# A change to a kernel

A Trainium2 kernel in Tile for eight cores. Each change is traced through the code before it is run; then its result is given, and at the end why.

## The inputs

From the reference program:

~~~python
D_MODEL = 1024
BATCH = 1
SEQ = 512
DEPTH = 1
FOX_HEADS = 8
FOX_HEAD_DIM = 64
FOX_WIDTH = FOX_HEADS * FOX_HEAD_DIM
Q_BLOCK = 128
SSD_HEADS = 8
SSD_HEAD_DIM = 64
SSD_WIDTH = SSD_HEADS * SSD_HEAD_DIM
SSD_GROUPS = 2
SSD_STATE = 64
SSD_CONV = 4
SSD_CHUNK = 128
SSD_CONV_DIM = SSD_WIDTH + 2 * SSD_GROUPS * SSD_STATE
S5_GROUP = 16
S5_WIDTH = 512
S5_GROUPS = S5_WIDTH // S5_GROUP
S5_STATE = 64
D_FF = 2816
FFN_CONV = 3
N_BRANCH = 3
BRANCH_WIDTH = 512
ALPHA = (2 * DEPTH) ** 0.25
BETA = (8 * DEPTH) ** -0.25
LN_EPS = 1e-5
RMS_EPS = 1e-5
D_IN_PROJ = 3 * FOX_WIDTH + FOX_HEADS + SSD_WIDTH + SSD_CONV_DIM + SSD_HEADS + S5_WIDTH + N_BRANCH * D_MODEL
kernel_name = "fox_ssd_s5_gated_hybrid_deepnorm"
_first_inputs = setup_float32
_narrow_inputs = setup_float32
~~~

The reference program's inputs, by name, type and shape, before any split over the cores:

~~~text
x: bfloat16 [1, 512, 1024]
w_in: bfloat16 [1, 1024, 6416]
fox_f_bias: bfloat16 [1, 8]
ssd_conv_w: bfloat16 [1, 4, 768]
ssd_conv_b: bfloat16 [1, 768]
ssd_dt_bias: bfloat16 [1, 8]
ssd_a_log: bfloat16 [1, 8]
ssd_d: bfloat16 [1, 8]
ssd_norm_w: bfloat16 [1, 512]
s5_a_re: bfloat16 [1, 32, 64]
s5_a_im: bfloat16 [1, 32, 64]
s5_b_re: bfloat16 [1, 32, 64, 16]
s5_b_im: bfloat16 [1, 32, 64, 16]
s5_c_re: bfloat16 [1, 32, 16, 64]
s5_c_im: bfloat16 [1, 32, 16, 64]
s5_log_step: bfloat16 [1, 32]
s5_d: bfloat16 [1, 512]
s5_w_glu: bfloat16 [1, 512, 512]
s5_b_glu: bfloat16 [1, 512]
w_branch: bfloat16 [1, 3, 512, 1024]
b_gate: bfloat16 [1, 3, 1024]
w_out: bfloat16 [1, 1024, 1024]
ln1_g: bfloat16 [1, 1024]
ln1_b: bfloat16 [1, 1024]
ffn_w_up: bfloat16 [1, 1024, 5632]
ffn_conv_w: bfloat16 [1, 3, 5632]
ffn_conv_b: bfloat16 [1, 5632]
ffn_w_down: bfloat16 [1, 2816, 1024]
ln2_g: bfloat16 [1, 1024]
ln2_b: bfloat16 [1, 1024]
~~~

## The kernel

This version passes the check below. Parts that the changes do not touch are left out, as marked.

~~~python
import math
import ml_dtypes
import numpy as np
import concourse.bass as bass
from concourse import mybir
from concourse.kernels.custom_comms.operand import get_peer_info
from concourse.libnrt import PhysicalAddress, logical_to_physical_core_id
F32 = mybir.dt.float32
BF = mybir.dt.bfloat16
A = mybir.AluOpType
AF = mybir.ActivationFunctionType
AX = mybir.AxisListType
ALL8 = ("core_a", "core_b", "hbm")
GROUPS = [list(range(8))]
O_Q, O_K, O_V, O_F, O_Z, O_X, O_DT, O_U, O_G = 0, 512, 1024, 1536, 1544, 2056, 2824, 2832, 3344
DFF = 2816
ALPHA = 2.0 ** 0.25
MAGIC = 12582912.0
def input_shard_spec():
    return {
        "fox_f_bias": (None, ALL8),
        "ssd_dt_bias": (None, ALL8),
        "ssd_a_log": (None, ALL8),
        "ssd_d": (None, ALL8),
        "s5_a_re": (None, ALL8, None),
        "s5_a_im": (None, ALL8, None),
        "s5_b_re": (None, ALL8, None, None),
        "s5_b_im": (None, ALL8, None, None),
        "s5_c_re": (None, ALL8, None, None),
        "s5_c_im": (None, ALL8, None, None),
        "s5_log_step": (None, ALL8),
        "s5_d": (None, ALL8),
    }
def _to_first(pa, first):
    at = [PhysicalAddress.from_phys(logical_to_physical_core_id(first + r, pa.node_id), node_id=pa.node_id) for r in range(8)]
    return [get_peer_info(a, at[0]) for a in at]
def _const_table():
    p = np.arange(128)
    ident = np.eye(128, dtype=np.float32)
    mask_t = np.where(p[None, :] < p[:, None], -1e30, 0.0)
    mask_q = np.where(p[None, :] > p[:, None], 1e30, 0.0)
    half = np.where((p[:, None] // 64) == (p[None, :] // 64), 1.0, 0.0)[:, ::64]
    dvec = np.tile(np.arange(9), (128, 1))
    cvec = np.tile(np.arange(64), (128, 1))
    sgn = np.where(p < 64, 1.0, -1.0)[:, None]
    gmask = np.stack([(p % 64 // 16 == g) for g in range(4)], 1)
    cols = [ident, mask_t, mask_q, dvec, cvec, sgn, -sgn, gmask, half]
    offs, o = [], 0
    for c in cols:
        offs.append((o, o + c.shape[1]))
        o += c.shape[1]
    return np.concatenate(cols, 1).astype(ml_dtypes.bfloat16), offs
def kernel(tc, ins, outs):
    nc = tc.nc
    V, S, G, T, Y = nc.vector, nc.scalar, nc.gpsimd, nc.tensor, nc.sync
    out = outs[0][0]
    x, w_in = ins["x"][0], ins["w_in"][0]
    pid = nc.partition_id()
    table, offs = _const_table()
    ctab = nc.inline_tensor(table, name="ctab")
    import contextlib
    st = contextlib.ExitStack()
    ET = mybir.EngineType
    with st:
        st.enter_context(tc.manual_schedule(engines={ET.PE, ET.Activation, ET.DVE, ET.Pool}))
        sb = st.enter_context(tc.sbuf_pool(name="sb", bufs=1))
        pp = st.enter_context(tc.psum_pool(name="pp", bufs=8))
        W32 = {"cum", "cfb", "ab", "th", "th2", "zt", "sz", "yg", "yr", "ax", "ax1",
               "yr2", "angt", "ang", "bt1", "bt2", "ct1", "ct2", "r1", "r2", "gs", "g1", "h1", "h2", "sinc", "sp", "am",
               "y1", "y2", "e0", "e1", "e2", "e3", "tsb", "w_fdr", "lg0", "lg1", "lg2", "lg3", "sg0", "sg1", "sg2",
               "og", "fs00", "fs01", "fs10", "fs11", "fs20", "fs21"}
        W16 = {"mt0", "mt1", "mt2", "mt3", "pb0", "pb1", "pb2", "pb3", "pts0", "pts1", "pts2", "pts3", "xh1", "xh2", "sq",
               "mg0", "mg1", "mg2", "x1t", "ob", "vT", "eya", "eyb", "xbb", "tgl", "eyc", "fv2", "fg2"}
        TAGS = {"xs": "big_a", "ro": "big_a", "ncm": "big_b", "rx": "big_b"}
        def tl(shape, dt, name):
            if name in W32:
                return sb.tile(shape, dt, name=name, tag="w32", bufs=14)
            if name in W16:
                return sb.tile(shape, dt, name=name, tag="w16", bufs=8)
            if name in TAGS:
                return sb.tile(shape, dt, name=name, tag=TAGS[name])
            return sb.tile(shape, dt, name=name)
        rot = [0]
        def bank(i, dt=F32, n=512):
            return pp.tile([128, n], dt, name="bk", tag=f"b{i}", bufs=1)
        def ps(dt=F32, n=512):
            rot[0] += 1
            return bank((rot[0] - 1) % 6, dt, n)
        xs = tl([128, 4, 1024], BF, "xs")
        xr = x.rearrange("(b p) d -> p b d", p=128)
        ct = tl([128, table.shape[1]], BF, "ct")
        ls = tl([128, 4], BF, "ls")
        sar = tl([4, 2, 2, 64], BF, "sar")
        b1 = tl([128, 4, 16], BF, "b1")
        cn1 = tl([64, 2, 64], BF, "cn1")
        w3 = w_in.rearrange("(k p) c -> p k c", p=128)
        w_fd = tl([128, 8, 2], BF, "w_fd")
        wall = sb.tile([128, 7, 8, 128], BF, name="wall", tag="big16a")
        w_uc, w_xb, w_qk, w_vz = [wall[:, i] for i in range(4)]
        w_g0 = wall[:, 4]
        w_g12 = wall[:, 5:7].rearrange("p y k c -> p (y k c)").rearrange("p (k c) -> p k c", k=8)
        w_g = [w_g0, w_g12[:, :, 0:128], w_g12[:, :, 128:256]]
        grp = pid // 4
        colb = tl([128, 17], BF, "colb")
        cbb = tl([128, 2], BF, "cbb")
        nwq = tl([128, 4], BF, "nwq")
        bgl = tl([128, 512], BF, "bgl")
        cw = ins["ssd_conv_w"][0].rearrange("k c -> c k")
        one = lambda n: ins[n][0].rearrange("(c o) -> c o", o=1)
        def wcol(q, dst, off, n=64):
            q.dma_start(out=dst, in_=w3[:, :, bass.ds(off, n)])
        V.memset(colb[:], 0.0)
        V.memset(cbb[:], 0.0)
        G.memset(bgl[:], 0.0)
        with nc.allow_non_contiguous_dma(reason="small parameters"):
            S.dma_start(out=ct[:], in_=ctab[:, :])
            G.dma_start(out=ls[:], in_=ins["s5_log_step"][0].partition_broadcast(128))
            Y.dma_start(out=xs[:, 0, :], in_=xr[:, 0, :])
            Y.dma_start(out=xs[:, 1, :], in_=xr[:, 1, :])
            for i, off in enumerate((O_F, O_DT)):
                Y.dma_start(out=w_fd[:, :, i:i + 1], in_=w3[:, :, bass.ds(off + pid, 1)])
            Y.dma_start(out=xs[:, 2, :], in_=xr[:, 2, :])
            Y.dma_start(out=xs[:, 3, :], in_=xr[:, 3, :])
            for i, nm in enumerate(("s5_a_re", "s5_a_im")):
                S.dma_start(out=sar[:, i], in_=ins[nm][0].unsqueeze(1).to_broadcast([4, 2, 64]))
            G.dma_start(out=colb[0:64, 0:1], in_=ins["fox_f_bias"][0].partition_broadcast(64))
            G.dma_start(out=colb[64:128, 0:1], in_=ins["ssd_dt_bias"][0].partition_broadcast(64))
            G.dma_start(out=colb[:, 1:2], in_=ins["ssd_a_log"][0].partition_broadcast(128))
            G.dma_start(out=colb[64:128, 13:17], in_=cw[bass.ds(640 + grp * 64, 64), :])
            G.dma_start(out=colb[0:64, 13:17], in_=cw[bass.ds(640 + grp * 64, 64), :])
            G.dma_start(out=colb[0:64, 9:13], in_=cw[bass.ds(pid * 64, 64), :])
            G.dma_start(out=colb[64:128, 9:13], in_=cw[bass.ds(512 + grp * 64, 64), :])
            wcol(Y, w_uc[:, :, 0:64], O_U + pid * 64)
            wcol(Y, w_uc[:, :, 64:128], O_X + 640 + grp * 64)
            wcol(Y, w_xb[:, :, 0:64], O_X + pid * 64)
            wcol(Y, w_xb[:, :, 64:128], O_X + 512 + grp * 64)
            for i, nm in enumerate(("s5_b_re", "s5_b_im")):
                G.dma_start(out=b1[64 * i:64 * i + 64], in_=ins[nm][0].rearrange("g n h -> n g h"))
            cbc = ins["ssd_conv_b"][0].rearrange("(c o) -> c o", o=1)
            G.dma_start(out=cbb[0:64, 1:2], in_=cbc[bass.ds(640 + grp * 64, 64), :])
            G.dma_start(out=cbb[0:64, 0:1], in_=cbc[bass.ds(pid * 64, 64), :])
            G.dma_start(out=cbb[64:128, 0:1], in_=cbc[bass.ds(512 + grp * 64, 64), :])
            for i, nm in enumerate(("s5_c_re", "s5_c_im")):
                Y.dma_start(out=cn1[:, i, :], in_=ins[nm][0].rearrange("g h n -> (g h) n"))
            wcol(Y, w_vz[:, :, 0:64], O_V + pid * 64)
            wcol(Y, w_vz[:, :, 64:128], O_Z + pid * 64)
            wcol(Y, w_qk[:, :, 0:64], O_Q + pid * 64)
            wcol(Y, w_qk[:, :, 64:128], O_K + pid * 64)
            G.dma_start(out=colb[0:64, 5:6], in_=one("s5_d"))
            G.dma_start(out=colb[64:128, 2:3], in_=ins["ssd_d"][0].partition_broadcast(64))
            wcol(Y, w_g0, O_G + pid * 128, 128)
            wcol(Y, w_g12, O_G + 1024 + pid * 256, 256)
            bgf = ins["b_gate"][0].rearrange("r d -> (r d)")
            Y.dma_start(out=colb[:, 6:7], in_=bgf[bass.ds(pid * 128, 128)].rearrange("(c o) -> c o", o=1))
            Y.dma_start(out=colb[:, 7:9], in_=bgf[bass.ds(1024 + pid * 256, 256)].rearrange("(i p) -> p i", p=128))
            Y.dma_start(out=nwq[:], in_=ins["ssd_norm_w"][0].rearrange("(q a) -> q a", a=4))
            Y.dma_start(out=bgl[0:1], in_=ins["s5_b_glu"][:, :])
        wge = tl([128, 4, 512], BF, "wge")
        Y.dma_start(out=wge[:], in_=ins["s5_w_glu"][0].rearrange("(q a) c -> q a c", a=4))
        wab = sb.tile([128, 3, 4, 1024], BF, name="wab", tag="big24")
# ... lines 161 to 165 left out
        wo3 = ins["w_out"][0].rearrange("(k p) c -> p k c", p=128)
        xres = tl([64, 1024], BF, "xres")
        def load_up(h):
            G.memset(wu[:, 0, 352 * h:352 * h + 1], 0.0)
            Y.dma_start(out=wu[:, :, 352 * h:352 * h + 352], in_=wu3[:, :, bass.ds(DFF * h + pid * 352, 352)])
        lnr = tl([16, 128], BF, "lnr")
        for i, nm in enumerate(("ln1_g", "ln1_b")):
            Y.dma_start(out=lnr[8 * i:8 * i + 8], in_=ins[nm][0].rearrange("(t p) -> t p", p=128))
        MS = (128, 128, 96)
        fcr = tl([4, 2, 352], BF, "fcr")
        for h in range(2):
            Y.dma_start(out=fcr[0:3, h, :], in_=ins["ffn_conv_w"][0][:, bass.ds(DFF * h + pid * 352, 352)])
            Y.dma_start(out=fcr[3:4, h, :], in_=ins["ffn_conv_b"][:, bass.ds(DFF * h + pid * 352, 352)])
        junkl = tl([128, 2, 1], BF, "junkl")
        lng = tl([128, 2, 512], BF, "lng")
        wdv = ins["ffn_w_down"][0].rearrange("(r c) d -> r c d", r=8)
        wdt = [None] * 3
        def load_out(lo, hi):
            G.memset(wo[:, lo, 0:1], 0.0)
            Y.dma_start(out=wo[:, lo:hi], in_=wo3[:, lo:hi])
        def load_ln2():
            for i, nm in enumerate(("ln2_g", "ln2_b")):
                for h in range(2):
                    Y.dma_start(out=lng[64 * h:64 * h + 64, i, :],
                                in_=ins[nm][0, 512 * h:512 * h + 512].partition_broadcast(64))
        def load_down(m, lo=0, hi=None):
            hi = 8 if hi is None else hi
            if lo == 0:
                wdt[m] = sb.tile([128, (8, 8, 6)[m], 1024], BF, name=f"wd{m}", tag=("big24", "big16a", "big16b")[m])
            if m < 2:
                G.memset(wdt[m][:, lo, 0:1], 0.0)
                Y.dma_start(out=wdt[m][:, lo:hi], in_=wdv[lo:hi, 128 * m:128 * m + 128].rearrange("r c d -> c r d"))
                return
            G.memset(wdt[m][16 * lo:16 * hi, 0, 0:1], 0.0)
            for r in range(lo, hi):
                Y.dma_start(out=wdt[m][16 * r:16 * r + 16], in_=wdv[r, 256:352].rearrange("(p a) d -> p a d", a=6))
        def cst(i):
            return ct[:, offs[i][0]:offs[i][1]]
# ... lines 204 to 208 left out
        def keep_warm(n):
            wps = ps()
            for _ in range(n):
                T.matmul(wps[:], lhsT=oneb[:, 0:128], rhs=oneb[:], start=True, stop=True)
# ... lines 213 to 237 left out
        xtg = sb.tile([128, 12, 512], BF, name="xtg", tag="big16b")
        xT = xtg[:, 0:8, :]
        tg = xtg[:, 8:12, :]
        def xt_pe(b):
            tp = ps(BF, 1024)
            for k in range(8):
                T.transpose(tp[:, k * 128:k * 128 + 128], xs[:, b, k * 128:k * 128 + 128], idb)
            return tp[:].rearrange("p (k r) -> p k r", k=8)
        def xt_copy(b, tv, whole=False):
            if whole:
                V.tensor_copy(xT[:, :, b * 128:b * 128 + 128], tv)
                return
            V.tensor_copy(xT[:, 0:4, b * 128:b * 128 + 128], tv[:, 0:4, :])
            S.copy(xT[:, 4:8, b * 128:b * 128 + 128], tv[:, 4:8, :])
        def frac(dst, src, tmp):
            V.tensor_scalar(tmp, src, MAGIC, MAGIC, op0=A.add, op1=A.subtract)
            V.tensor_tensor(dst, src, tmp, op=A.subtract)
        step = tl([128, 4], F32, "step")
        S.activation(step[:], ls[:], AF.Exp)
        w_fdr = tl([128, 8, 128], BF, "w_fdr")
        def rep(i):
            S.copy(w_fdr[:, :, 64 * i:64 * i + 64], w_fd[:, :, i:i + 1].to_broadcast([128, 8, 64]))
        fd = bank(7)
        def fd_block(b):
            for k in range(8):
                T.matmul(fd[:, 128 * b:128 * b + 128], lhsT=w_fdr[:, k, :], rhs=xT[:, k, 128 * b:128 * b + 128],
                         start=(k == 0), stop=(k == 7))
# ... lines 265 to 310 left out
        def proj(w):
            o = ps()
            for k in range(8):
                T.matmul(o[:], lhsT=w[:, k, :], rhs=xT[:, k, :], start=(k == 0), stop=(k == 7))
            return o
        V.tensor_tensor(a_s, turn[:].unsqueeze(2).to_broadcast([128, 4, 9]), dv_b, op=A.mult)
        V.tensor_tensor(a_c, t8[:].unsqueeze(2).to_broadcast([128, 4, 64]),
                        cvec.unsqueeze(1).to_broadcast([128, 4, 64]), op=A.mult)
        V.tensor_scalar(ang[:, 0, :], ang[:, 1, :], 0.25, None, op0=A.add)
        frac(ang[:], ang[:], angt[:])
        hb = tl([128, 4], F32, "hb")
        G.tensor_copy(dec[:], mag[:, :, 8:9].to_broadcast([128, 4, 64]))
        G.memset(dec[:, :, 0:1], 0.0)
        sp = tl([128, 512], F32, "sp")
        S.activation(sp[:], fd[:], AF.Softplus, scale=nsgn, bias=sb0[:])
        cum = tl([128, 512], F32, "cum")
        V.tensor_tensor_scan(cum[:], onesr[:], sp[:], 0.0, op0=A.mult, op1=A.add)
        k4 = tl([128, 8, 4], F32, "k4")
        nre, t0, t1, den, kre, kim, t2, t3 = [k4[:, i, :] for i in range(8)]
        V.tensor_tensor(t0, lam[:], lam[:], op=A.mult)
        V.tensor_tensor(t1, aim[:], aim[:], op=A.mult)
        V.tensor_tensor(den, t0, t1, op=A.add)
        V.reciprocal(den, den)
        V.tensor_scalar(na[:], na[:], -1.0, None, op0=A.mult)
        ident2 = tl([64, 2, 64], BF, "ident2")
        a_hi = float(ml_dtypes.bfloat16(2 * ALPHA))
        for k, v in enumerate((a_hi, 2 * ALPHA - a_hi)):
            V.tensor_scalar(ident2[:, k, :], idb[0:64, 0:64], v, None, op0=A.mult)
        nid = tl([128, 128], BF, "nid")
# ... lines 340 to 351 left out
        cs = tl([128, 2, 292], F32, "cs")
        S.activation(cs[:], ang[:], AF.Sin, scale=6.283185)
        COS, SIN = cs[:, 0, 36:292], cs[:, 1, 36:292]
        sinc = tl([128, 256], F32, "sinc")
# ... lines 356 to 366 left out
        def conv(lhs, src, m):
            o = ps()
            T.matmul(o[0:m, :], lhsT=lhs[:, 3, :], rhs=src, start=True, stop=False, skip_group_check=True)
            for k in (1, 2, 3):
                T.matmul(o[0:m, k:512], lhsT=lhs[:, 3 - k, :], rhs=src[:, 0:512 - k], start=False, stop=(k == 3),
                         skip_group_check=True)
            return o
# ... lines 374 to 386 left out
        for h in range(2):
            sl = slice(64 * h, 64 * h + 64)
            S.activation(cfb[sl], cum[0:64], AF.Copy, scale=-1.0)
        for h in (1, 0):
            sl = slice(64 * h, 64 * h + 64)
            S.activation(ab[sl], cum[64:128], AF.Copy, scale=na[64:128])
        S.activation(c2[:], cc[0:64, :], AF.Silu, bias=cbf[0:64, 1:2])
        b2s = tl([128, 4, 16], F32, "b2s")
        V.tensor_scalar(b2s[0:64], b1[64:128], -1.0, None, op0=A.mult)
        V.tensor_copy(b2s[64:128], b1[0:64])
        PQ = tl([128, 2, 4, 9], F32, "PQ")
        V.tensor_tensor(PQ[:], cs[:, :, 0:36].rearrange("p t (g d) -> p t g d", g=4),
                        mag[:].unsqueeze(1).to_broadcast([128, 2, 4, 9]), op=A.mult)
        p1, q1 = PQ[:, 0, :, 1], PQ[:, 1, :, 1]
        V.tensor_scalar(nre, p1, -1.0, None, op0=A.add)
        V.tensor_tensor(t1, q1, aim[:], op=A.mult)
        V.tensor_tensor(t2, q1, lam[:], op=A.mult)
        V.tensor_tensor(t0, nre, lam[:], op=A.mult)
        V.tensor_tensor(t3, nre, aim[:], op=A.mult)
        V.tensor_tensor(t0, t0, t1, op=A.add)
        V.tensor_tensor(t2, t2, t3, op=A.subtract)
        V.tensor_tensor(kre, t0, den, op=A.mult)
# ... lines 409 to 416 left out
        V.tensor_tensor(tb[:, 1], b1[:], kim_b, op=A.mult)
        V.tensor_tensor(bb[:, 0], bb[:, 0], tb[:, 0], op=A.add)
        V.tensor_tensor(bb[:, 1], bb[:, 1], tb[:, 1], op=A.subtract)
        c12 = tl([128, 2, 64], F32, "c12")
# ... lines 421 to 432 left out
        for i in range(4):
            G.tensor_tensor(ncm[:, i, 128 * i:128 * i + 128], cfb[:, 128 * i:128 * i + 128], mask_q, op=A.add)
            if i > 0:
                G.tensor_copy(ncm[:, i, 0:128 * i], cfb[:, 0:128 * i])
# ... lines 437 to 439 left out
        def dgh(ap):
            return ap.rearrange("p g d -> p d g")[:, 0:8, :].unsqueeze(3).to_broadcast([128, 8, 4, 16])
        def bgh(ap):
            return ap.unsqueeze(1).to_broadcast([128, 8, 4, 16])
        V.tensor_tensor(bt1[:], dgh(PQ[:, 0]), bgh(bb[:, 0]), op=A.mult)
        V.tensor_tensor(bt2[:], dgh(PQ[:, 1]), bgh(bb[:, 1]), op=A.mult)
        V.tensor_copy(bbp[:].rearrange("p (g x) -> p g x", x=80)[:, :, 0:16], bb[:, 0])
        V.tensor_tensor(bad[:], bt1[:], bt2[:], op=A.add)
        V.tensor_copy(u3[64:128, :, 1:8], u3[0:64, :, 0:7])
        am = tl([128, 4, 128], F32, "am")
        V.tensor_tensor(am[:], ab[:].rearrange("p (b l) -> p b l", b=4),
                        mask_t.unsqueeze(1).to_broadcast([128, 4, 128]), op=A.add)
        cx = conv(dgx, xbb[:], 128)
        tps = ps(BF, 1024)
# ... lines 454 to 468 left out
        kT = tl([64, 512], BF, "kT")
        S.activation(qT[:], qk[0:64, :], AF.Copy, scale=-0.125)
        S.copy(kT[:], qk[64:128, :])
        tgt = [tl([128, 8, 64], BF, f"tgate{r}") for r in range(3)]
        gps_ = [None] * 3
        def gate(r, lo=0, hi=8):
            if lo == 0:
                gps_[r] = bank((6, 5, 6)[r])
            for k in range(lo, hi):
                T.matmul(gps_[r][:], lhsT=w_g[r][:, k, :], rhs=xT[:, k, :], start=(k == 0), stop=(k == 7))
        def gate_t(r):
            S.activation(tgt[r][:].rearrange("p s f -> p (s f)"), gps_[r][:], AF.Tanh, scale=0.5, bias=hb[:, r:r + 1])
        rgts = tl([128, 8, 64], BF, "rgt0")
        rgtp = tl([128, 8, 2, 64], BF, "rgt12")
# ... lines 483 to 486 left out
        PAT = dict(rearrange="R (p a) S f -> S (R p) a f", sizes={"a": 4})
        GPAT = dict(rearrange="R p S f -> S p R f")
        s64 = lambda ap: ap.rearrange("p (s f) -> p s f", s=8)
        cx1 = tc.collective(replica_groups=GROUPS, shared_outs=[rgts[:], rgtp[:]] + [t[:] for t in rb], sems=6)
        c = cx1.__enter__()
        load_out(0, 4)
        for g in range(4):
            V.tensor_scalar(tg[:, g, :], tsb[:], gmask[:, g:g + 1], None, op0=A.mult)
        cav = ca[:, 64:].rearrange("p (g x) -> p g x", x=592)[:, :, 0:576].rearrange("p g (d k) -> p g d k", k=64)
        V.tensor_tensor(cav[:, :, :, 0:16], ct1[:], ct2[:], op=A.add)
        V.tensor_scalar(hb[:, 0:3], colb[:, 6:9], 0.5, None, op0=A.mult)
        dd = tl([64, 1], F32, "dd")
# ... lines 499 to 506 left out
        def CA(g, d0, d1=None):
            d1 = d0 + 1 if d1 is None else d1
            return ca[:, 64 + g * 576 + d0 * 64:64 + g * 576 + d1 * 64]
# ... lines 510 to 527 left out
        V.scalar_tensor_tensor(r2[64:128], xps[0:64, 0:256], -1.0, SIN[64:128], op0=A.mult, op1=A.mult)
        V.tensor_tensor(r1[:], r1[:], r2[:], op=A.add)
        V.tensor_reduce(sc[:], scj[:], axis=AX.X, op=A.add)
        V.tensor_tensor_scan(gs[:], dec[:].rearrange("p g c -> p (g c)"), r1[:], 0.0, op0=A.mult, op1=A.add)
        gate(0, 0, 4)
        es = [tl([128, 512], F32, f"e{j}") for j in range(4)]
        S.activation(junk[:], nhalf[0:1, 0:2], AF.Exp)
        def decay(j):
            n = 512 - 128 * j
            S.activation(es[j][:, 0:128], am[:, j, :], AF.Exp, bias=sc[:, j:j + 1])
            if j < 3:
                S.activation(es[j][:, 128:n], ab[:, j * 128 + 128:512], AF.Exp, bias=sc[:, j:j + 1])
# ... lines 540 to 557 left out
        def score(i):
            n = 128 * (i + 1)
            T.matmul(lps[i], lhsT=qT[:, i * 128:i * 128 + 128], rhs=kT[:, 0:n], start=True, stop=True)
# ... lines 561 to 566 left out
        yps = bank(7)
        y3 = yps[:, 0:256].rearrange("p (c j) -> p c j", j=4)
        for d in range(4):
            T.matmul(y3[:, :, d:4], lhsT=kt[:, 2 * d:2 * d + 2, :], rhs=u3[:, :, 1:8 - 2 * d:2], start=(d == 0), stop=False,
                     skip_group_check=True)
        gate(0, 4, 8)
        l1 = bank(4)
        lps[1] = l1[:, 0:256]
        score(1)
        h1 = tl([128, 256], F32, "h1")
        h2 = tl([128, 256], F32, "h2")
        G.tensor_tensor(h1[:], gs[:], COS, op=A.mult)
        G.tensor_tensor(h2[0:64], gs[64:128], sinc[64:128], op=A.mult)
        G.tensor_tensor(h2[64:128], gs[0:64], sinc[0:64], op=A.mult)
        G.tensor_tensor(hp[:, :, 1:64], h1[:].rearrange("p (g c) -> p g c", g=4)[:, :, 0:63],
                        h2[:].rearrange("p (g c) -> p g c", g=4)[:, :, 0:63], op=A.add)
        ro = tl([128, 8, 512], BF, "ro")
        G.memset(ro[:, 0:4], 0.0)
        for i in (0, 2, 3, 1):
            n = 128 * (i + 1)
            V.tensor_tensor_reduce(lgs[i][:, 0:n], lps[i], ncm[:, i, 0:n], 1.0, 3.0e38, op0=A.add, op1=A.min,
                                   accum_out=mns[i][:])
        gate(1, 0, 4)
        for g in range(4):
            for j in range(4):
                T.matmul(y3[:, :, j], lhsT=CA(g, 2 * j + 1, 2 * j + 3), rhs=hp[:, g, :], start=False, stop=(g == 3 and j == 3),
                         skip_group_check=True)
        gy = tl([64, 512], BF, "gy")
        g1 = tl([128, 256], F32, "g1")
        pbs = [tl([128, 512], BF, f"pb{i}") for i in range(4)]
        rs4 = tl([128, 4], F32, "rs4")
        def num(i):
            n = 128 * (i + 1)
            S.activation(pbs[i][:, 0:n], lgs[i][:, 0:n], AF.Exp, scale=-1.0, bias=mns[i][:], accum_out=rs4[:, i:i + 1])
        for i in (0, 2, 3, 1):
            num(i)
        S.activation(g1[:], yps[:, 0:256], AF.Square, scale=0.044715 ** 0.5)
        gate_t(0)
        mts = [tl([128, 512], BF, f"mt{j}") for j in range(4)]
        def mul(e, j):
            n = 512 - 128 * j
            e.tensor_tensor(mts[j][:, 0:n], gps[j], es[j][:, 0:n], op=A.mult)
        mul(V, 0)
        mul(V, 1)
        mul(V, 3)
        mul(V, 2)
        V.reciprocal(rs4[:], rs4[:])
        dgs = []
        for i in range(4):
            dgs.append(tl([128, 128], BF, f"dg{i}"))
            V.tensor_scalar(dgs[i][:], idb, rs4[:, i:i + 1], None, op0=A.mult)
        V.scalar_tensor_tensor(g1[:], g1[:], 1.0, yps[:, 0:256], op0=A.add, op1=A.mult)
        S.activation(g1[:], g1[:], AF.Tanh, scale=(2 / math.pi) ** 0.5)
        incs = {}
        def send(dst, src, i, pat):
            incs[i] = (c.remote_dma_broadcast_einops(dst[:], src, remote_sem=c.sems[i], **pat), dst)
        def arrive(i):
            return c.wait_inc(c.sems[i], incs[i][0], acquire=[incs[i][1][:]])
        send(rgt[0], tgt[0][:], 3, GPAT)
        G.memset(xres[:, 0:1], 0.0)
        Y.dma_start(out=xres[:], in_=x[bass.ds(pid * 64, 64), :])
        pts_ = []
        def fox_t(i):
            n = 128 * (i + 1)
            pt = fps[i]
            for j in range(i + 1):
                T.matmul(pt[:, j * 128:j * 128 + 128], lhsT=pbs[i][:, j * 128:j * 128 + 128], rhs=dgs[i][:], start=True, stop=True)
            pts = tl([128, 512], BF, f"pts{i}")
            S.copy(pts[:, 0:n], pt[:, 0:n])
            pts_.append(pts)
        def pv(i):
            for j in range(i + 1):
                T.matmul(ya[0:64, i * 128:i * 128 + 128], lhsT=vn[:, j, :], rhs=pts_[i][:, j * 128:j * 128 + 128],
                         start=(j == 0), stop=(j == i))
        ys = bank(3)
        T.matmul(ys[64:128, :], lhsT=dsk[64:128], rhs=xs2[64:128], start=True, stop=False, skip_group_check=True)
        for j in (0, 1, 3, 2):
            n = 512 - 128 * j
            T.matmul(ys[64:128, j * 128:512], lhsT=xdt[:, j, :], rhs=mts[j][:, 0:n], start=False, stop=(j == 2),
                     skip_group_check=True)
        fps = [bank(4), bank(2), bank(6), bank(0)]
        for i in range(4):
            fox_t(i)
        gate(1, 4, 8)
        yg = tl([128, 512], BF, "ygb")
        V.tensor_tensor(yg[64:128], ys[64:128, :], sz[64:128], op=A.mult)
        send(rb[1], s64(yg[64:128]), 1, PAT)
        for e in range(2):
            hl = slice(64 * e, 64 * e + 64)
            V.scalar_tensor_tensor(gy[:].rearrange("p (x e) -> p e x", e=2)[:, e, :], g1[hl], 1.0, yps[hl, 0:256], op0=A.add, op1=A.mult)
        send(rb[2], s64(gy[:]), 2, PAT)
        load_out(4, 5)
        gate_t(1)
        ya = bank(1)
        for i in range(4):
            pv(i)
        send(rgt[1], tgt[1][:], 4, GPAT)
        eya = tl([64, 512], BF, "eya")
        V.tensor_copy(eya[:], ya[0:64, :])
        load_out(5, 8)
        send(rb[0], s64(eya[:]), 0, PAT)
        arrive(1)
        arrive(2)
        gate(2, 0, 4)
        sq = tl([128, 4, 64], BF, "sqr")
        V.tensor_tensor(sq[:], rb[1][:], rb[1][:], op=A.mult)
        mq = bank(4)
        for a in range(4):
            T.matmul(mq[0:64, 0:2], lhsT=sq[:, a, :], rhs=halfb, start=(a == 0), stop=(a == 3))
        gate(2, 4, 8)
        gate_t(2)
        rqg = tl([128, 256], BF, "rqg")
        V.tensor_scalar(rqg[:], rb[2][:].rearrange("p a f -> p (a f)"), 0.25, None, op0=A.mult)
        rq = tl([64, 2], F32, "rq")
        V.tensor_scalar(rq[:], mq[0:64, 0:2], 1.0 / 256, 1e-5, op0=A.mult, op1=A.add)
        G.tensor_tensor(rq[:], rq[:], nhalf[0:64, 0:2], op=A.pow)
        send(rgt[2], tgt[2][:], 5, GPAT)
        load_up(0)
        load_up(1)
        G.memset(ro[:, 4:8], 0.0)
        rbn = tl([128, 4, 64], BF, "rbn")
        V.tensor_tensor(rbn[:], rb[1][:], nwq[:].unsqueeze(2).to_broadcast([128, 4, 64]), op=A.mult)
        rqx = tl([64, 2, 64], BF, "rqx")
        V.tensor_copy(rqx[:], rq[:].unsqueeze(2).to_broadcast([64, 2, 64]))
        gl = bank(2)
        for a2 in range(4):
            for a in range(4):
                T.matmul(gl[:, a2 * 64:a2 * 64 + 64], lhsT=wge[:, a, :].rearrange("p (q a) -> p a q", a=4)[:, a2, :],
                         rhs=rb[2][:, a, :], start=(a == 0), stop=False)
            T.matmul(gl[:, a2 * 64:a2 * 64 + 64], lhsT=bgl[:, :].rearrange("p (q a) -> p a q", a=4)[:, a2, :],
                     rhs=twos[:], start=False, stop=True)
        tgl = tl([128, 256], BF, "tgl")
        S.activation(tgl[:], gl[:, 0:256], AF.Tanh, scale=0.25)
        rbp = bank(4)
        T.matmul(rbp[:, 0:64], lhsT=rqx[:].rearrange("p g q -> p (g q)"), rhs=idb[0:64, 0:64], start=True, stop=True)
        eyb = tl([128, 4, 64], BF, "eyb")
        V.tensor_tensor(eyb[:], rbn[:], rbp[:, 0:64].unsqueeze(1).to_broadcast([128, 4, 64]), op=A.mult)
        eyc = tl([128, 4, 64], BF, "eyc")
        V.scalar_tensor_tensor(eyc[:].rearrange("p a f -> p (a f)"), tgl[:], 1.0, rqg[:], op0=A.add, op1=A.mult)
        for i in (0, 3, 4, 5):
            arrive(i)
        cx1.__exit__(None, None, None)
        rot[0] = 0
        def branch(r, y):
            m = tl([128, 512], BF, f"mg{r}")
            for c_ in range(2):
                pr = ps()
                for t in range(4 * c_, 4 * c_ + 4):
                    for a in range(4):
                        T.matmul(pr[:, t % 4 * 64:t % 4 * 64 + 64], lhsT=wab[:, r, a, t * 128:t * 128 + 128], rhs=y[:, a, :],
                                 start=(a == 0), stop=(a == 3))
                sl = slice(256 * c_, 256 * c_ + 256)
                V.scalar_tensor_tensor(m[:, sl], rgt_of[r][:, sl], 1.0, pr[:, 0:256],
                                       op0=A.add, op1=A.mult)
                if r == 1:
                    G.tensor_tensor(m0[:, sl], m0[:, sl], m[:, sl], op=A.add)
                if r == 2:
                    V.tensor_tensor(mg[:].rearrange("p s f -> p (s f)")[:, sl], m0[:, sl], m[:, sl], op=A.add)
            return m
        mg = tl([128, 8, 64], BF, "mg")
        m0 = branch(0, rb[0])
        branch(1, eyb)
        branch(2, eyc)
        load_down(0, 0, 5)
        fct = ps(BF, 1024)
        for m in range(3):
            for h in range(2):
                T.transpose(fct[0:MS[m], 4 * (2 * m + h):4 * (2 * m + h) + 4], fcr[:, h, 128 * m:128 * m + MS[m]], idb[0:4, 0:4])
        T.transpose(fct[:, 32:48], lnr[:], idb[0:16, 0:16])
        fcol = tl([128, 6, 4], F32, "fcol")
        V.tensor_copy(fcol[:, 0:4].rearrange("p a b -> p (a b)"), fct[:, 0:16])
        V.tensor_copy(fcol[0:96, 4:6].rearrange("p a b -> p (a b)"), fct[0:96, 16:24])
        lnp = tl([128, 2, 8], F32, "lnp")
        V.tensor_copy(lnp[:].rearrange("p a b -> p (a b)"), fct[:, 32:48])
# ... lines 741 to 743 left out
        for t in range(8):
            for k in range(2):
                T.matmul(mo[t // 2][:, t % 2 * 64:t % 2 * 64 + 64], lhsT=xres[:, t * 128:t * 128 + 128], rhs=ident2[:, k, :],
                         start=(k == 0 and t % 2 == 0), stop=False, skip_group_check=True)
        for c_ in range(2):
            for t in range(8):
                for r in range(4 * c_, 4 * c_ + 4):
                    T.matmul(mo[t // 2][:, t % 2 * 64:t % 2 * 64 + 64], lhsT=wo[:, r, t * 128:t * 128 + 128], rhs=mg[:, r, :],
                             start=False, stop=(r == 7), skip_group_check=True)
        def layernorm(src, gi, outs_, tag, done):
            y = tl([128, 512], F32, f"y{tag}")
            yq = sb.tile([128, 8, 2, 64], BF, name=f"yq{tag}", tag="yq")
            st_ = ps()
            for c in range(4):
                yc = yq[:, 2 * c:2 * c + 2]
                if c % 2 == 0:
                    V.tensor_copy(yc[:, :, 0, :], v8(src[c][:, 0:128]))
                    V.tensor_tensor(yc[:, :, 1, :], yc[:, :, 0, :], yc[:, :, 0, :], op=A.mult)
                else:
                    S.copy(yc[:, :, 0, :], v8(src[c][:, 0:128]))
                    S.activation(yc[:, :, 1, :], v8(src[c][:, 0:128]), AF.Square)
                for t in range(2 * c, 2 * c + 2):
                    T.matmul(st_[:, 0:128], lhsT=avg[:], rhs=yq[:, t].rearrange("p a f -> p (a f)"),
                             start=(t == 0), stop=(t == 7), skip_group_check=True)
            mu = st_[:, 0:64]
            mus = tl([128, 64], F32, f"mus{tag}")
            m2 = tl([128, 64], F32, f"m2{tag}")
            vr = tl([128, 64], F32, f"vr{tag}")
            S.activation(m2[:], mu, AF.Square)
            V.tensor_copy(mus[:], mu)
            V.tensor_tensor(vr[:], st_[:, 64:128], m2[:], op=A.subtract)
            S.activation(vr[:], vr[:], AF.Abs_reciprocal_sqrt, bias=eps4[:])
            xh = [tl([128, 2, 64], BF, f"xh{tag}{c}") for c in range(4)]
            mub2 = mus[:].unsqueeze(1).to_broadcast([128, 2, 64])
            def centre(c):
                V.tensor_tensor(v8(y[:, 128 * c:128 * c + 128]), v8(src[c][:, 0:128]), mub2, op=A.subtract)
            centre(0)
            centre(1)
            for c in range(4):
                V.tensor_tensor(xh[c][:], v8(y[:, 128 * c:128 * c + 128]), vr[:].unsqueeze(1).to_broadcast([128, 2, 64]), op=A.mult)
                for i in range(2):
                    t = 2 * c + i
                    g_, b_ = lnp[:, gi, t:t + 1], lnp[:, gi + 1, t:t + 1]
                    if i == 1:
                        V.tensor_scalar(outs_[t][:], xh[c][:, i, :], g_, b_, op0=A.mult, op1=A.add)
                    else:
                        S.activation(outs_[t][:], xh[c][:, i, :], AF.Identity, bias=b_, scale=g_)
                done(2 * c + 1)
                done(2 * c)
                if c < 2:
                    centre(c + 2)
        x1t = [tl([128, 64], BF, f"x1t{i}") for i in range(8)]
        rxt = tl([128, 8, 8, 64], BF, "rx")
        rx = [rxt[:, i] for i in range(8)]
        ax1 = tl([128, 512], F32, "ax1")
        ORD = (1, 0, 3, 2, 5, 4, 7, 6)
        with tc.collective(replica_groups=GROUPS, shared_outs=[rxt[:]], sems=8) as c3:
            inc3 = {}
            def done1(i):
                inc3[i] = c3.remote_dma_broadcast_einops(rx[i], x1t[i][:], remote_sem=c3.sems[i], repeat="R p f -> S p R f")
            layernorm(mo, 0, x1t, "1", done1)
            load_down(0, 5, 8)
            for i in range(8):
                G.tensor_scalar(ax1[:, 64 * i:64 * i + 64], x1t[i][:], ALPHA, None, op0=A.mult)
            for i in ORD:
                c3.wait_inc(c3.sems[i], inc3[i], acquire=[rx[i]])
        S.activation(junk[:], nhalf[0:1, 0:2], AF.Silu)
        keep_warm(11)
        rh = [tl([128, (8, 8, 6)[m], 64], BF, f"rh{m}") for m in range(3)]
        hms = [tl([128, 8, 64], BF, f"hm{m}") for m in range(3)]
        dn = [bank(6), bank(7), None]
        DT = (0, 4, 7, 8)
        at = lambda t: [(i, t - DT[i]) for i in range(3) if DT[i] <= t < DT[i + 1]][0]
        ups = {}
        ub_ = iter((0, 1, 2, 5, 0))
        def up(m, h, lo=0, hi=8):
            n, o = MS[m], 352 * h + 128 * m
            if lo == 0:
                ups[m, h] = bank(next(ub_))
            for k in ORD[lo:hi]:
                T.matmul(ups[m, h][0:n, :], lhsT=wu[:, k, o:o + n], rhs=rx[k],
                         start=(k == 1), stop=(k == 6))
        for k in range(8):
            up(0, 1, k, k + 1)
            up(0, 0, k, k + 1)
        with tc.collective(replica_groups=GROUPS, shared_outs=[t[:] for t in rh], sems=3) as c:
            def tap0(s, m, h, u_):
                n, fc = MS[m], fcol[:, 2 * m + h, :]
                S.activation(s[0:n], u_[0:n], AF.Identity, bias=fc[0:n, 3:4], scale=fc[0:n, 2:3])
            def taps(s, m, h, u_):
                n, fc = MS[m], fcol[:, 2 * m + h, :]
                for k in (1, 2):
                    V.scalar_tensor_tensor(s[0:n, k:512], u_[0:n, 0:512 - k], fc[0:n, 2 - k:3 - k], s[0:n, k:512],
                                           op0=A.mult, op1=A.add)
            load_down(1, 0, 4)
            load_down(1, 4, 8)
            inc = []
            hb = [bank(3), bank(4)]
            V.memset(hb[0][0:96, 0:2], 0.0)
            for m in range(2):
                n = MS[m]
                s1 = tl([128, 512], F32, f"fs{m}1")
                s0 = tl([128, 512], F32, f"fs{m}0")
                sg = tl([128, 512], F32, f"sg{m}")
                hf = hms[m][:].rearrange("p s f -> p (s f)")
                if m > 0:
                    up(2, 1)
                    g1_ = tl([128, 512], F32, "fs21")
                    tap0(g1_, 2, 1, ups[2, 1])
                    taps(g1_, 2, 1, ups[2, 1])
                    up(m, 1)
                tap0(s1, m, 1, ups[m, 1])
                taps(s1, m, 1, ups[m, 1])
                if m > 0:
                    up(m, 0)
                tap0(s0, m, 0, ups[m, 0])
                S.activation(sg[0:n], s1[0:n], AF.Silu)
                taps(s0, m, 0, ups[m, 0])
                G.tensor_tensor(hf[0:n], sg[0:n], s0[0:n], op=A.mult)
                if m == 0:
                    load_down(2, 0, 4)
                if m == 1:
                    load_down(2, 4, 6)
                if m == 1:
                    c.wait_inc(c.sems[0], inc[0], acquire=[rh[0][:]])
                inc.append(c.remote_dma_broadcast_einops(rh[m][:], hms[m][:], remote_sem=c.sems[m], **GPAT))
            hf = hms[2][0:96].rearrange("p s f -> p (s f)")
            s1 = g1_
            s0 = tl([128, 2, 256], F32, "fs20")[0:96]
            v2 = tl([128, 2, 256], BF, "fv2")[0:96]
            sg = tl([128, 2, 256], BF, "fg2")[0:96]
            fc = fcol[0:96, 4, :]
            for c2_ in range(2):
                b = hb[c2_]
                for k in ORD:
                    T.matmul(b[0:96, 2:258], lhsT=wu[:, k, 256:352], rhs=rx[k][:, 4 * c2_:4 * c2_ + 4, :],
                             start=(k == 1), stop=(k == 6), skip_group_check=True)
            S.copy(hb[1][0:96, 0:2], hb[0][0:96, 256:258])
            for c2_ in range(2):
                b, sc = hb[c2_], s0[:, c2_]
                S.activation(sc, b[0:96, 2:258], AF.Identity, bias=fc[:, 3:4], scale=fc[:, 2:3])
                if c2_ == 0:
                    S.activation(sg.rearrange("p a f -> p (a f)"), s1[0:96], AF.Silu)
                V.scalar_tensor_tensor(sc, b[0:96, 1:257], fc[:, 1:2], sc, op0=A.mult, op1=A.add)
                V.scalar_tensor_tensor(v2[:, c2_], b[0:96, 0:256], fc[:, 0:1], sc, op0=A.mult, op1=A.add)
                V.tensor_tensor(hf[:, 256 * c2_:256 * c2_ + 256], sg[:, c2_], v2[:, c2_], op=A.mult)
            c.wait_inc(c.sems[1], inc[1], acquire=[rh[1][:]])
            load_down(2, 6, 8)
            i0 = c.remote_dma_broadcast_einops(rh[2][:], hms[2][0:96], remote_sem=c.sems[2],
                                               rearrange="R (p a) S f -> S (R p) a f", sizes={"a": 6})
            G.memset(lng[:, :, 0:1], 0.0)
            load_ln2()
            c.wait_inc(c.sems[2], i0, acquire=[rh[2][:]])
        S.activation(junk[:], eps[0:1, 0:1].to_broadcast([1, 2]), AF.Abs_reciprocal_sqrt)
        dn[2] = bank(1)
        for m in range(3):
            for r in range(8) if m < 2 else (0,):
                for t in range(8):
                    i, o = at(t)
                    for a in (r,) if m < 2 else range(6):
                        T.matmul(dn[i][:, o * 64:o * 64 + 64], lhsT=wdt[m][:, a, t * 128:t * 128 + 128], rhs=rh[m][:, a, :],
                                 start=(m == 0 and r == 0 and o == 0), stop=(m == 2 and a == 5), skip_group_check=True)
        ob = tl([128, 512], BF, "ob")
        y2 = tl([128, 8, 64], BF, "y2")
        q2 = tl([128, 8, 64], BF, "q2")
        rot[0] = 0
        yr = [ps(BF, 1024), ps(BF, 1024)]
        st2 = ps()
        for c in range(3):
            lo, hi = DT[c:c + 2]
            V.tensor_tensor(y2[:, lo:hi], v8(dn[c][:, 0:64 * (hi - lo)]), v8(ax1[:, 64 * lo:64 * hi]), op=A.add)
            S.activation(q2[:, lo:hi], y2[:, lo:hi], AF.Square)
            for t in range(lo, hi):
                h = t // 4
                T.transpose(yr[t % 4 // 2][64 * h:64 * h + 64, t % 2 * 128:t % 2 * 128 + 128], y2[:, t, :], idb)
            for k, src in enumerate((y2, q2)):
                for t in range(lo, hi):
                    for h in range(2):
                        T.matmul(st2[64 * h:64 * h + 64, k:k + 1], lhsT=src[:, t, :], rhs=avg[:, 0:1],
                                 start=(t == 0 and k == 0), stop=(t == 7), skip_group_check=True)
        V.tensor_copy(junkl[:], lng[:, :, 0:1])
        sv = tl([128, 5], F32, "sv")
        V.tensor_copy(sv[:, 0:2], st2[:, 0:2])
        V.scalar_tensor_tensor(sv[:, 2:3], sv[:, 0:1], sv[:, 0:1], sv[:, 1:2], op0=A.mult, op1=A.subtract)
        S.activation(sv[:, 3:4], sv[:, 2:3], AF.Abs_reciprocal_sqrt, scale=-1.0, bias=eps[:])
        og = tl([128, 512], F32, "og")
        halves = [slice(0, 256), slice(256, 512)]
        for c, sl in enumerate(halves):
            V.scalar_tensor_tensor(og[:, sl], yr[c][:, 0:256], sv[:, 0:1], lng[:, 0, sl], op0=A.subtract, op1=A.mult)
        for sl in halves:
            V.scalar_tensor_tensor(ob[:, sl], og[:, sl], sv[:, 3:4], lng[:, 1, sl], op0=A.mult, op1=A.add)
        with tc.collective(replica_groups=GROUPS, shared_outs=[ro[:]], sems=4) as c4:
            for arm in tc.SwitchCoreId([ET.Pool], n=256):
                rank = arm.logical % 8
                ways = _to_first(arm.pa, arm.logical % 128 - rank)
                quads = [(c, h, slice(64 * h, 64 * h + 64), slice(256 * c, 256 * c + 256)) for c in range(2) for h in range(2)]
                for c, h, pl, sl in quads:
                    c4.remote_dma(ro[pl, rank, sl], ob[pl, sl], remote_sem=c4.sems[2 * c + h], pid=ways[rank].peer_pid,
                                  routing_id=ways[rank].peer_routing_id, dma_engine_mask=ways[rank].peer_dma_mask)
                if rank == 0:
# ... lines 944 to 951 left out
~~~

## The check

Each version is built for the chip and then run in the instruction-level simulator with its race detector on. The run must end, and the outputs must be finite and agree with the reference within bounds. A version can fail by a data race, a semaphore race, a deadlock, NaN or inf, wrong values, a read of memory that it has not written, or a refusal by the build. The simulator fills memory that was never written with NaN and refuses most reads of bytes that still belong to an earlier tile. Tile gives a tile its slot at its first write; tiles of one tag take their slots in the order in which the code first writes them, while other ready work may be reordered; a deadlock over slots is found when the kernel is built.

## Change 1, to the kernel above

~~~diff
--- before.py
+++ after.py
@@ -68,7 +68,7 @@
         W32 = {"cum", "cfb", "ab", "th", "th2", "zt", "sz", "yg", "yr", "ax", "ax1",
                "yr2", "angt", "ang", "bt1", "bt2", "ct1", "ct2", "r1", "r2", "gs", "g1", "h1", "h2", "sinc", "sp", "am",
                "y1", "y2", "e0", "e1", "e2", "e3", "tsb", "w_fdr", "lg0", "lg1", "lg2", "lg3", "sg0", "sg1", "sg2",
-               "og", "fs00", "fs01", "fs10", "fs11", "fs20", "fs21"}
+               "og", "fs00", "fs01", "fs10", "fs11", "fs20", "fs21", "ft0", "ft1"}
         W16 = {"mt0", "mt1", "mt2", "mt3", "pb0", "pb1", "pb2", "pb3", "pts0", "pts1", "pts2", "pts3", "xh1", "xh2", "sq",
                "mg0", "mg1", "mg2", "x1t", "ob", "vT", "eya", "eyb", "xbb", "tgl", "eyc", "fv2", "fg2"}
         TAGS = {"xs": "big_a", "ro": "big_a", "ncm": "big_b", "rx": "big_b"}
@@ -623,8 +623,7 @@
         def arrive(i):
             return c.wait_inc(c.sems[i], incs[i][0], acquire=[incs[i][1][:]])
         send(rgt[0], tgt[0][:], 3, GPAT)
-        G.memset(xres[:, 0:1], 0.0)
-        Y.dma_start(out=xres[:], in_=x[bass.ds(pid * 64, 64), :])
+        load_out(4, 5)
         pts_ = []
         def fox_t(i):
             n = 128 * (i + 1)
@@ -655,7 +654,8 @@
             hl = slice(64 * e, 64 * e + 64)
             V.scalar_tensor_tensor(gy[:].rearrange("p (x e) -> p e x", e=2)[:, e, :], g1[hl], 1.0, yps[hl, 0:256], op0=A.add, op1=A.mult)
         send(rb[2], s64(gy[:]), 2, PAT)
-        load_out(4, 5)
+        G.memset(xres[:, 0:1], 0.0)
+        Y.dma_start(out=xres[:], in_=x[bass.ds(pid * 64, 64), :])
         gate_t(1)
         ya = bank(1)
         for i in range(4):
@@ -803,8 +803,6 @@
                 inc3[i] = c3.remote_dma_broadcast_einops(rx[i], x1t[i][:], remote_sem=c3.sems[i], repeat="R p f -> S p R f")
             layernorm(mo, 0, x1t, "1", done1)
             load_down(0, 5, 8)
-            for i in range(8):
-                G.tensor_scalar(ax1[:, 64 * i:64 * i + 64], x1t[i][:], ALPHA, None, op0=A.mult)
             for i in ORD:
                 c3.wait_inc(c3.sems[i], inc3[i], acquire=[rx[i]])
         S.activation(junk[:], nhalf[0:1, 0:2], AF.Silu)
@@ -830,9 +828,9 @@
             def tap0(s, m, h, u_):
                 n, fc = MS[m], fcol[:, 2 * m + h, :]
                 S.activation(s[0:n], u_[0:n], AF.Identity, bias=fc[0:n, 3:4], scale=fc[0:n, 2:3])
-            def taps(s, m, h, u_):
+            def taps(s, m, h, u_, which=(1, 2)):
                 n, fc = MS[m], fcol[:, 2 * m + h, :]
-                for k in (1, 2):
+                for k in which:
                     V.scalar_tensor_tensor(s[0:n, k:512], u_[0:n, 0:512 - k], fc[0:n, 2 - k:3 - k], s[0:n, k:512],
                                            op0=A.mult, op1=A.add)
             load_down(1, 0, 4)
@@ -847,13 +845,12 @@
                 sg = tl([128, 512], F32, f"sg{m}")
                 hf = hms[m][:].rearrange("p s f -> p (s f)")
                 if m > 0:
-                    up(2, 1)
-                    g1_ = tl([128, 512], F32, "fs21")
-                    tap0(g1_, 2, 1, ups[2, 1])
-                    taps(g1_, 2, 1, ups[2, 1])
                     up(m, 1)
                 tap0(s1, m, 1, ups[m, 1])
-                taps(s1, m, 1, ups[m, 1])
+                s2 = tl([128, 512], F32, f"ft{m}")
+                S.activation(s2[0:n], ups[m, 1][0:n], AF.Copy, scale=fcol[0:n, 2 * m + 1, 0:1])
+                taps(s1, m, 1, ups[m, 1], (1,))
+                G.tensor_tensor(s1[0:n, 2:512], s1[0:n, 2:512], s2[0:n, 0:510], op=A.add)
                 if m > 0:
                     up(m, 0)
                 tap0(s0, m, 0, ups[m, 0])
@@ -861,23 +858,28 @@
                 taps(s0, m, 0, ups[m, 0])
                 G.tensor_tensor(hf[0:n], sg[0:n], s0[0:n], op=A.mult)
                 if m == 0:
-                    load_down(2, 0, 4)
+                    load_down(2, 0, 2)
                 if m == 1:
-                    load_down(2, 4, 6)
+                    load_down(2, 2, 6)
                 if m == 1:
                     c.wait_inc(c.sems[0], inc[0], acquire=[rh[0][:]])
                 inc.append(c.remote_dma_broadcast_einops(rh[m][:], hms[m][:], remote_sem=c.sems[m], **GPAT))
+            for i in range(8):
+                G.tensor_scalar(ax1[:, 64 * i:64 * i + 64], x1t[i][:], ALPHA, None, op0=A.mult)
             hf = hms[2][0:96].rearrange("p s f -> p (s f)")
-            s1 = g1_
+            s1 = tl([128, 512], F32, "fs21")
             s0 = tl([128, 2, 256], F32, "fs20")[0:96]
             v2 = tl([128, 2, 256], BF, "fv2")[0:96]
             sg = tl([128, 2, 256], BF, "fg2")[0:96]
             fc = fcol[0:96, 4, :]
+            up(2, 1)
             for c2_ in range(2):
                 b = hb[c2_]
                 for k in ORD:
                     T.matmul(b[0:96, 2:258], lhsT=wu[:, k, 256:352], rhs=rx[k][:, 4 * c2_:4 * c2_ + 4, :],
                              start=(k == 1), stop=(k == 6), skip_group_check=True)
+            tap0(s1, 2, 1, ups[2, 1])
+            taps(s1, 2, 1, ups[2, 1])
             S.copy(hb[1][0:96, 0:2], hb[0][0:96, 256:258])
             for c2_ in range(2):
                 b, sc = hb[c2_], s0[:, c2_]
~~~

### Trace

1. Hunks in order.
   - (a) `W32` gains "ft0", "ft1": tag w32, 14 slots.
   - (b) After `send(rgt[0], ...)`, the `xres` memset and load become `load_out(4, 5)`: buffers `wo`, `xres`.
   - (c) After `send(rb[2], ...)`, the reverse exchange.
   - (d) The eight `ax1` products on GpSimd leave the c3 block.
   - (e) `taps` gains `which=(1, 2)`.
   - (f) In the m loop, `up(2, 1)`, its taps and `g1_` go. Half h=1 gets a ScalarE product `s2` (ft0, ft1) and a GpSimd add in place of tap k=2. PSUM banks shift through `ub_`.
   - (g) `load_down(2, 0, 4)` and `(2, 4, 6)` become `(2, 0, 2)` and `(2, 2, 6)`: `wdt[2]`, partition ranges.
   - (h) `ax1` is written after the loop; `fs21` is now `s1`; `up(2, 1)` and its taps stand around the hb matmuls.

2. Hunks b and c. Does `wo[:, 4]` have a slot, and is anything read early? `load_out(0, 4)` already wrote `wo` just after the collective opened, so the tile has its slot. `load_out(4, 5)` does `G.memset(wo[:, 4, 0:1], 0.0)` and then `wo[:, 4:5] <- wo3[:, 4:5]`. The overlap orders the load behind the memset. `load_out(5, 8)` still covers 5, 6, 7, so all eight rows are filled before `lhsT=wo[:, r, ...]`. `xres` is first written one block later; its first reader is the matmul with `lhsT=xres[:, t * 128:...]`, after cx1 closes. That tracked dependency closes both.

3. Hunk a with d, f and h: can w32 deadlock? First writes from `y1` on are: y1, fs01, ft0, fs00, sg0, fs11, ft1, fs10, sg1, ax1, fs21, fs20, og. That is 13 tiles on 14 slots. Each takes a slot last held by a tile from before `y1`, such as g1, h1, h2 or the lg and e tiles, whose printed readers stand earlier in the code. No tile in the list waits for another in the list. Each slot is sized to the largest tile of the tag, and ft0 at 128 x 512 fp32 is 2 KiB per partition, the same as `fs01`; the slot count is unchanged, so space does not grow.

4. Hunk d: are the bytes of `ax1` written before they are read? The reader is `v8(ax1[:, 64 * lo:64 * hi])` in the final loop. The writer loops i=0 (columns 0:64), i=4 (256:320), i=7 (448:512), reading `x1t[i]`, whose names are not in `W16`, so each has its own tag. The remote DMAs of `x1t[i]` only read it. Nothing rewrites it. On GpSimd the products stand after the send of m=1 and before `wait_inc(c.sems[1], ...)`; they need only `x1t`, so no wait depends on them in a circle.

5. Hunk f, banks. `ub_` is (0, 1, 2, 5, 0). Formerly (0,1)->0, (0,0)->1, (2,1)->2, (1,1)->5, (1,0)->0. Now (0,1)->0, (0,0)->1, (1,1)->2, (1,0)->5, (2,1)->0. Five calls still draw five values. The second tenant of bank 0 is `ups[2, 1]`; the first, `ups[0, 1]`, is read by tap0, `s2` and tap 1 of m=0. All those come before `up(2, 1)` in code, and none needs a later PE instruction, so the bank is released. hb is on banks 3 and 4, dn on 6 and 7, and `dn[2]` takes bank 1 after the block. No bank has two live tenants.

6. Hunk f, arithmetic. tap0 gives s1 = u*fc[2] + fc[3]. With `which=(1,)`, columns 1:512 gain u[0:511]*fc[1]. `s2` = u*fc[0], since `scale=fcol[0:n, 2 * m + 1, 0:1]`, and `s1[0:n, 2:512] += s2[0:n, 0:510]`: 510 columns each side, the same term as the former k=2. ScalarE reads PSUM and writes SBUF; the GpSimd add has SBUF operands only, as the Trainium skill's PSUM page requires. The Silu reads s1 after that add, through the tracked dependency. ScalarE and VectorE both read the bank of `ups[m, 1]`; that page warns of a collision even between two reads, and the framework orders a same-bank pair of engines within one tensor. That warning is answered.

7. Hunk h, the last third. `up(2, 1)`: n=96, columns 608:704 of `wu`, loaded by `load_up(1)`. tap0 writes all 512 columns of `s1[0:96]`; taps then use k=1 and 2. ScalarE order is tap0, the `hb` copy, tap of chunk 0, Silu; the Silu waits for VectorE's taps, which wait only for tap0. `s1[0:96]` is written under the name the Silu reads. No printed line uses `g1_` any more; lines 944 to 951 are left out.

8. Hunk g, coverage. For m=2, `load_down` writes `wdt[m][16 * lo:16 * hi, 0, 0:1]` by a GpSimd memset and then 16 partitions for each r. The calls are (0,2): partitions 0:32; (2,6): 32:96; (6,8): 96:128. Rows 0 to 7 are each loaded once, and lo == 0 occurs once, so one tile is made. Values are right.

9. Hunk g, legality of the memset operands. Formerly the ranges were 0:64, 64:96 and 96:128. The new middle one starts at partition 32 and has 64 partitions, so it runs through quadrant 1 into quadrant 2. Is such a start and count allowed for a compute operand? The printed compute operands start at 0 (64, 96 or 128 partitions), at 64 (at most 64) or at 96 (32 partitions, the memset of `load_down(2, 6, 8)`). No printed one starts at 32. Every former range lies in an aligned block of its own size or starts at 0; 32:96 is neither: a 64-partition operand is not on a 64-partition boundary.

10. The Trainium skill says that an operand is one start address with a single partition count taken from dim 0, and that the machine is grouped in 32-partition quadrants, but it does not say which counts go with a start of 32. Nothing printed closes this question. The loads themselves are DMAs and are not engine operands, so only the memset is exposed. A refusal would come at the build, before any simulated instruction.

11. Weighing. Hunks a to f and h close: slots, banks, arithmetic and order all agree. The one unclosed access is `G.memset(wdt[2][32:96, 0, 0:1], 0.0)`, a misaligned 64-partition span that no passing operand resembles. If it is refused, that happens on every schedule and is met first. The forecast is a refusal by the build over that operand's partition range, with a pass as the alternative should the start of 32 accept 64 partitions.

Verdict before the run: the build refuses it (chance of passing: 24 in 100).

### Result

The version was refused by the build.

~~~text
AssertionError: Memset output 0 (wd2_1174) accesses 64 partitions starting at partition 32; an SBUF/PSUM operand of a non-DMA instruction must start at partition 0 (up to 128 partitions), 64 (up to 64) or 32 or 96 (up to 32)
~~~

## Trying a fix

Step 9 already found it: output 0, `wd2_1174`, is `wdt[2]`, and `load_down(2, 2, 6)` makes its memset start at partition 32 and cover 64, where at most 32 fit. The four rows have to be filled by calls whose memsets keep to legal ranges.

~~~diff
--- before.py
+++ after.py
@@ -861,5 +861,6 @@
                     load_down(2, 0, 2)
                 if m == 1:
-                    load_down(2, 2, 6)
+                    load_down(2, 2, 4)
+                    load_down(2, 4, 6)
                 if m == 1:
                     c.wait_inc(c.sems[0], inc[0], acquire=[rh[0][:]])
~~~

The memsets of `wdt[2]` now cover 0:32, 32:64, 64:96 and 96:128, each legal, and rows 0 to 7 are still loaded once with one tile made. One GpSimd memset is added and no buffer. The remaining risk is a fault hidden by the build refusal, in the `w32` slots, the shifted banks or the GpSimd order; steps 3, 5 and 6 hold on these, so a pass is likely. Chance of passing: 87 in 100.

The patched version passed the check.

The run confirms that splitting the call removes the refusal; it tests the change's hunks only together and was not made on a chip. For the check, the patch cures the fault: the same 64 partitions are set and loaded, and the price is one more GpSimd memset. The forecast's "steps 3, 5 and 6 hold on these" is too wide: step 3 counts 13 tiles, and the printed code gives 14. No other printed `load_down` call needs mending.

## Why change 1 failed

The rule that decides the case comes from the message: a non-DMA operand may start at 0 with up to 128 partitions, at 64 with up to 64, or at 32 or 96 with up to 32. The earlier split of `wdt[2]` kept to it without naming it, since its boundaries gave memsets over 0:64, 64:96 and 96:128. The 16-partition loads in the same function are DMAs, which the rule exempts.

On a chip. The build refuses this version, so no program exists and nothing reaches a chip.

The trace in hindsight. The forecast was right, by the true cause. Step 9 decided it by comparing the new span with the spans of the passing code; step 10 left the limit at start 32 open, and the message closes it at 32 partitions.

Step 3 is false in its count: "That is 13 tiles on 14 slots." `W32` also holds "y2", and `y2 = tl([128, 8, 64], BF, "y2")` is first written between fs20 and og, so the printed code gives 14 tiles on 14 slots. Each of them can still take a slot last held by a tile from before `y1`, so the step's conclusion does not change, and the patched version passed with these slots.

Step 9's list of counts at start 0 is also incomplete: `fcr[:, h, ...]` has 4 partitions, `lnr[:]` has 16 and `nhalf[0:1, 0:2]` has 1. This does not touch its finding about 32:96.

To carry over. When a change re-splits a range that feeds a partition slice, work out start and count for each compute operand in the helper, memsets included, and test them against the limits the message gives: up to 128 partitions from start 0, up to 64 from start 64, up to 32 from start 32 or 96, and no other start.
